# A change to a kernel

A Trainium2 kernel in Tile. Each change is traced through the code before it is run; then its result is given, and at the end why.

## The inputs

From the reference program:

~~~python
D_MODEL = 1024
BATCH = 1
SEQ = 512
DEPTH = 1
HG_HEADS = 8
HG_DK = 128
HG_DV = D_MODEL // HG_HEADS
HG_CHUNK = 32
NSA_HEADS = 8
NSA_GROUPS = 2
NSA_REP = NSA_HEADS // NSA_GROUPS
NSA_DK = 128
NSA_DV = 128
CMP_BLOCK = 32
CMP_STRIDE = 16
CMP_HIDDEN = 128
SLC_BLOCK = 64
SLC_TOPK = 16
WINDOW = 512
Q_BLOCK = 64
FORCE_SCORE = 1e4
REL_BUCKETS = 32
REL_MAX_DIST = 128
N_GROUPS = 4
EXP_PER_GROUP = 8
N_EXPERTS = N_GROUPS * EXP_PER_GROUP
TOPK_IN_GROUP = 2
D_EXPERT = D_MODEL // 2
MOE_BLOCK = 128
ALPHA = (2 * DEPTH) ** 0.25
BETA = (8 * DEPTH) ** -0.25
SPLITS = (HG_HEADS * HG_DK, HG_HEADS * HG_DK, HG_HEADS * HG_DV, HG_HEADS * HG_DV,
          NSA_HEADS * NSA_DK,
          NSA_GROUPS * NSA_DK, NSA_GROUPS * NSA_DV,
          NSA_GROUPS * NSA_DK, NSA_GROUPS * NSA_DV,
          NSA_GROUPS * NSA_DK, NSA_GROUPS * NSA_DV,
          3 * NSA_HEADS, D_MODEL, D_MODEL)
D_IN = sum(SPLITS)
kernel_name = 'hybrid_hgrn2_nsa_hmoe_block'
~~~

The reference program's inputs, by name, type and shape:

~~~text
x: float32 [1, 512, 1024]
c: float32 [1, 1024]
ada_w: float32 [1, 1024, 6144]
ada_b: float32 [1, 6144]
w_in: float32 [1, 1024, 8728]
b_in: float32 [1, 8728]
hg_lb_logits: float32 [2, 1024]
hg_norm_w: float32 [1, 1024]
cmp_pos_k: float32 [1, 32, 128]
cmp_w1_k: float32 [1, 4096, 128]
cmp_b1_k: float32 [1, 128]
cmp_w2_k: float32 [1, 128, 128]
cmp_pos_v: float32 [1, 32, 128]
cmp_w1_v: float32 [1, 4096, 128]
cmp_b1_v: float32 [1, 128]
cmp_w2_v: float32 [1, 128, 128]
rel_bias: float32 [8, 32]
w_br_hg: float32 [1, 1024, 1024]
w_br_nsa: float32 [1, 1024, 1024]
w_out: float32 [1, 1024, 1024]
ln1_g: float32 [1, 1024]
ln1_b: float32 [1, 1024]
router_grp_w: float32 [1, 1024, 4]
router_grp_b: float32 [1, 4]
router_exp_w: float32 [1, 1024, 32]
router_exp_b: float32 [1, 32]
exp_w1: float32 [1, 32, 1024, 512]
exp_w3: float32 [1, 32, 1024, 512]
exp_w2: float32 [1, 32, 512, 1024]
ln2_g: float32 [1, 1024]
ln2_b: float32 [1, 1024]
~~~

## The kernel

This version passes the check below. Parts that the changes do not touch are left out, as marked.

~~~python
import math
from contextlib import ExitStack
import numpy as np
import concourse.bass as bass
import concourse.tile as tile
from concourse import mybir
from concourse.bass import ds
from concourse._compat import with_exitstack
import concourse._compat as _compat
def _warn_once_fixed(msg, *args, **kwargs):
    pass
_compat.warn_once_per_call_stack = _warn_once_fixed
_compat.log.warn_once_per_call_stack = _warn_once_fixed
try:
    import concourse.bass as _b
    _b.log.warn_once_per_call_stack = _warn_once_fixed
except Exception:
    pass
F32 = mybir.dt.float32
F32R = mybir.dt.float32r
BF = mybir.dt.bfloat16
I32 = mybir.dt.int32
U32 = mybir.dt.uint32
AF = mybir.ActivationFunctionType
OP = mybir.AluOpType
AX = mybir.AxisListType
T, D = 512, 1024
NT = T // 128
KT = D // 128
HQ, HF, HI, HG, NQ = 0, 1024, 2048, 3072, 4096
KC, VC, KS, VS, KW, VW, NG, MGH, MGN = 5120, 5376, 5632, 5888, 6144, 6400, 6656, 6680, 7704
D_IN = 8728
NEG = -1e30
ALPHA = 2 ** 0.25
NE, FE = 32, 512
NOV = 20
SCALE = 128 ** -0.5
C_ID, C_TRI, C_IOTA, C_VAL, C_N = 0, 128, 256, 512, 513
# ... lines 39 to 55 left out
LOADS = [4, 4, 4, 4]
LN_D1, LN_D2 = 9000, 4500
MOD_F = 2
MOD_G = 2
SMALL = (8, 9)
PS_B = [0, 0]
SPREAD = [1, 1, 1, 13]
GK = 5
ORDER = [7, 0, 8, 1, 9, 2, 3, 4, 5, 6, 10]
ATT_D0, ATT_D1, ATT_D3 = 2500, [4500, 5000, 6500, 8000], 1300
CLOSE = [(0, "VV"), (2, "AVP"), (3, "AVP"), (1, "VV"), (4, "AVP"), (6, "AVP"), (5, "VV"), (7, "VV")]
class Weave:
    def __init__(self, cap=2):
        self.clk = 0.0
        self.cap = cap
        self.active = []
        self.pending = []
        self.done = set()
    def spawn(self, name, gen):
        self.pending.append((name, gen))
    def background(self, name, gen):
        self.active.append([self.clk, name, gen])
        self.cap += 1
    def fill(self):
        while len(self.active) < self.cap and self.pending:
            name, gen = self.pending.pop(0)
            self.active.append([self.clk, name, gen])
    def step(self, s):
        try:
            d = next(s[2])
            s[0] = self.clk + (d or 0.0)
        except StopIteration:
            self.active.remove(s)
            self.done.add(s[1])
            if s[1] == "late":
                self.cap -= 1
    def poll(self):
        while True:
            self.fill()
            ready = [s for s in self.active if s[0] <= self.clk]
            if not ready:
                return
            self.step(ready[0])
    def upto(self, name, there):
        while not there() and name not in self.done:
            while all(s[1] != name for s in self.active):
                name_, gen = self.pending.pop(0)
                self.active.append([self.clk, name_, gen])
            s = next(s for s in self.active if s[1] == name)
            self.clk = max(self.clk, s[0])
            self.step(s)
    def drain(self, names=None):
        while True:
            self.fill()
            left = {s[1] for s in self.active} | {n for n, _ in self.pending}
            if not left or (names is not None and not left & set(names)):
                return
            s = min(self.active, key=lambda x: x[0])
            self.clk = max(self.clk, s[0])
            self.step(s)
@with_exitstack
def hybrid_kernel(ctx, tc, a, out, dbg=None, stop=None):
    nc = tc.nc
    dbg = dbg or {}
    def probe(name, ap):
        if name in dbg:
            nc.gpsimd.dma_start(dbg[name], ap)
    ctx.enter_context(tc.manual_schedule())
    cp = ctx.enter_context(tc.tile_pool(name="cp", bufs=1))
    big = ctx.enter_context(tc.tile_pool(name="big", bufs=1))
    pp = ctx.enter_context(tc.tile_pool(name="pp", bufs=1, space=bass.MemoryType.PSUM))
    dr = ctx.enter_context(tc.tile_pool(name="dr", bufs=1, space=bass.MemoryType.DRAM))
    W = Weave()
    def Q(name, dt=F32):
        return big.tile([128, 1024], dt, name=name, tag="Q", bufs=36)
    def S(name, dt=F32):
        return big.tile([128, 512], dt, name=name, tag="S", bufs=24)
    def PS(name):
        return pp.tile([128, 512], F32, name=name, tag="ps", bufs=8)
    def small(name, w, dt=F32, bufs=2, tag=None):
        return cp.tile([128, w], dt, name=name, tag=tag or name, bufs=bufs)
    V, A, P_, PE = nc.vector, nc.scalar, nc.gpsimd, nc.tensor
# ... lines 138 to 151 left out
    def tr(o, i, idn):
        W.clk += 107
        PE.transpose(o, i, idn)
# ... lines 155 to 161 left out
    cst = cp.tile([128, C_N], F32, name="cst")
    A.dma_start(cst, a["cst"])
    A.preload_act_table_set("natural_log_exp_and_others")
    rows = S("rows")[:, 0:128]
    P_.dma_start(rows[0:52, :], a["b_in"][0, 0:6656].rearrange("(r p) -> r p", p=128))
# ... lines 167 to 180 left out
    ones = cp.tile([128, 128], F32, name="ones")
    V.memset(ones, 1.0)
    eps = cp.tile([128, 2], F32, name="eps")
# ... lines 184 to 198 left out
    def sigmoid(dst, src, nbias):
        A.activation(dst, src, AF.Exp, bias=nbias, scale=-1.0)
        A.activation(dst, dst, AF.Ln, bias=1.0)
        A.activation(dst, dst, AF.Exp, scale=-1.0)
# ... lines 203 to 207 left out
        def __init__(self, view, c0, n=256, kt=KT, raw=False, early=False):
            self.view, self.c0, self.n, self.kt, self.raw, self.early = view, c0, n, kt, raw, early
            self.kp = {128: 8, 256: 4, 280: 2}[n]
            self.np = kt // self.kp
            self.w, self.h, self.l = [], [], []
        def fetch1(self):
            kp, n, j = self.kp, self.n, len(self.w)
            w = Q("wst")[:, :kp * n].rearrange("p (k n) -> p k n", k=kp)
            nc.sync.dma_start(w, self.view[:, j * kp:(j + 1) * kp, self.c0:self.c0 + n])
            self.w.append(w)
        def fetch(self):
            while len(self.w) < self.np:
                self.fetch1()
        def split1(self, sub=None):
            kp, n, j = self.kp, self.n, len(self.h)
            wh = Q("wh", F32R)[:, :kp * n].rearrange("p (k n) -> p k n", k=kp)
            wl = Q("wl", F32R)[:, :kp * n].rearrange("p (k n) -> p k n", k=kp)
            if self.early:
                P_.tensor_mul(self.w[j], self.w[j], g1b[:, None, self.c0:self.c0 + n].to_broadcast([128, kp, n]))
            A.activation(wh, self.w[j], AF.Copy)
            (sub or V).tensor_sub(wl, self.w[j], wh.bitcast(F32))
            self.h.append(wh)
            self.l.append(wl)
        def split(self):
            while len(self.h) < self.np and not self.raw:
                self.split1()
        def H(self, k, c, m):
            return self.h[k // self.kp][:, k % self.kp, c:c + m]
        def L(self, k, c, m):
            return self.l[k // self.kp][:, k % self.kp, c:c + m]
    def three_k(ps, lh, ll, rh, rl, k, kt=KT):
        for j, (l, r) in enumerate(((lh, rh), (lh, rl), (ll, rh))):
            mm(ps, l(k), r(k), start=k == 0 and j == 0, stop=k == kt - 1 and j == 2)
    def proj_T(b, c, ps, sh=None, sl=None, ks=range(KT)):
        for k in ks:
            three_k(ps, lambda k: b.H(k, c, 128), lambda k: b.L(k, c, 128), sh or hh, sl or hl, k)
            if k % 2 == 1:
                yield
    def proj_tok(b, ps, i, sh=None, sl=None, n=None):
        sh, sl, n = sh or hh, sl or hl, n or b.n
        for k in range(KT):
            three_k(ps, lambda k: sh(k)[:, i * 128:(i + 1) * 128], lambda k: sl(k)[:, i * 128:(i + 1) * 128],
                    lambda k: b.H(k, 0, n), lambda k: b.L(k, 0, n), k)
            if k % 4 == 3:
                yield
    g1b = None
    def halves(name):
        q = [Q(name, F32R).rearrange("p (k t) -> p k t", k=2) for _ in range(4)]
        return lambda k: q[k // 2][:, k % 2, :]
# ... lines 257 to 275 left out
        for i, (b, body, pre) in enumerate(jobs):
# ... lines 277 to 291 left out
    def ada_fetch(c):
        t = []
        for s in range(2):
            u = []
            for j in range(2):
                w = Q("adaw").rearrange("p (k n) -> p k n", k=4)
                nc.sync.dma_start(w, ada[:, 4 * j:4 * j + 4, s * 1024 + c * 256:s * 1024 + (c + 1) * 256])
                u.append(w)
            t.append(u)
        adw.append(t)
# ... lines 302 to 314 left out
    cT = cp.tile([128, KT], F32, name="cT")
    ce = small("ce", KT, bufs=1)
    modb = cp.tile([128, 2, 8], F32, name="modb")
    def c_silu():
        sigmoid(ce, prow[:, 16:24], 0.0)
        V.tensor_mul(cT, ce, prow[:, 16:24])
        V.tensor_copy(modb[:, 0, :], prow[:, 0:8])
        V.tensor_scalar(modb[:, 1, :], prow[:, 8:16], 1.0, None, op0=OP.add)
    xT = [Q("xT").rearrange("p (k t) -> p k t", k=2) for _ in range(4)]
    stats = {}
    def x_norm(i):
        mv, rs = stats[i]
        V.scalar_tensor_tensor(rs[:, 1:2], mv[:, 0:1], -1.0, rs[:, 0:1], op0=OP.mult, op1=OP.mult)
        A.activation(xt[i], xt[i], AF.Identity, bias=rs[:, 1:2], scale=rs[:, 0:1])
    def x_transposed(i):
        for k4 in range(2):
            pt = PS("pxT")
            for k in range(4):
                tr(pt[:, k * 128:(k + 1) * 128], xt[i][:, (4 * k4 + k) * 128:(4 * k4 + k + 1) * 128], ident)
            src = pt.rearrange("p (k t) -> p k t", k=4)
            V.tensor_copy(xT[2 * k4][:, :, i * 128:(i + 1) * 128], src[:, 0:2])
            A.activation(xT[2 * k4 + 1][:, :, i * 128:(i + 1) * 128], src[:, 2:4], AF.Copy)
# ... lines 337 to 346 left out
    colT = cp.tile([128, 94], F32, name="colT")
    V.tensor_copy(colT, prow2[:, :94])
    b1k, b1v = colT[:, 92:93], colT[:, 93:94]
    ncolT = cp.tile([128, 68], F32, name="ncolT")
    V.tensor_scalar(ncolT, colT[:, :68], -1.0, None, op0=OP.mult)
    def bcol(off):
        j = off // 128 if off < 6656 else 52 + (off - MGH) // 128
        return colT[:, j:j + 1]
    def nbcol(off):
        j = off // 128 if off < 6656 else 52 + (off - MGH) // 128
        return ncolT[:, j:j + 1]
    hh = halves("hh")
    hl = halves("hl")
    modc = cp.tile([128, 2, 8], F32, name="modc")
# ... lines 361 to 366 left out
    def modulation(c):
        for k in range(4):
            for s in range(2):
                for j in range(2):
                    r = 64 * s + 32 * j
                    mm(pg[r:r + 32, 0:256], cT[:, 4 * j + k:4 * j + k + 1].to_broadcast([128, 32]), adw[c][s][j][:, k, :],
                       k == 0, k == 3, pos=(0, r))
        V.tensor_copy(mrow, pg[:, 0:256])
# ... lines 375 to 406 left out
    lb = cp.tile([128, 8], F32, name="lb")
    omlb = cp.tile([128, 8], F32, name="omlb")
    nomlb = cp.tile([128, 8], F32, name="nomlb")
# ... lines 410 to 420 left out
    mod_d = dr.tile([1, 4096], F32, name="mod_d")
# ... lines 422 to 446 left out
    ext_d = dr.tile([8, 640], F32, name="ext_d")
    ext2_d = dr.tile([8, 128, 640], F32, name="ext2_d")
# ... lines 449 to 457 left out
        def bkc(c, n, rows):
            j, o = divmod(c, 512)
            return bk[j][0:rows, o:o + n]
# ... lines 461 to 472 left out
    kcmp = cp.tile([128, 2, 32], F32, name="kcmp")
    V.memset(kcmp[:, :, 31:32], 0.0)
    vcmp = cp.tile([96, 2, 128], F32R, name="vcmp")
# ... lines 476 to 531 left out
    def key_out(ps, col, g, b):
        t = S("kf")
        V.tensor_scalar(t, ps, bcol(col + g * 128), None, op0=OP.add)
        s_ = slice(b * 512, (b + 1) * 512)
        o = g * 256 + b * 128
        A.activation(kTh[g][:, s_], t, AF.Copy)
        V.tensor_sub(kTl[g][:, s_], t, kTh[g][:, s_].bitcast(F32))
        A.activation(k0h[:, o:o + 128], kTh[g][:, b * 512:b * 512 + 128].bitcast(F32), AF.Copy)
        V.tensor_copy(k0l[:, o:o + 128], kTl[g][:, b * 512:b * 512 + 128].bitcast(F32))
# ... lines 541 to 545 left out
    def kw_job(b):
        for g in range(2):
            ps = PS("pk2")
            yield from proj_T(b, g * 128, ps)
            key_out(ps, KW, g, 1)
    vh = [Q("vth", F32R).rearrange("p (i d) -> p i d", i=NT) for _ in range(2)]
    vl = [Q("vtl", F32R).rearrange("p (i d) -> p i d", i=NT) for _ in range(2)]
    gts = cp.tile([128, NT, 24], F32, name="gts")
    def row_bias(col, n, name="hib"):
        bb = small(name, 280, bufs=1)
        P_.dma_start(bb[:, :n], a["b_in"][0:1, col:col + n].to_broadcast([128, n]))
        return bb
    def vs_job(col, q):
        def body(b):
            bb = row_bias(col, b.n)
            for i in range(NT):
                ps = PS("pvs")[:, :b.n]
                yield from proj_tok(b, ps, i)
                t = S("vf")
                V.tensor_add(t[:, :b.n], ps, bb[:, :b.n])
                A.activation(vh[q][:, i, :], t[:, 0:256], AF.Copy)
                V.tensor_sub(vl[q][:, i, :], t[:, 0:256], vh[q][:, i, :].bitcast(F32))
                if b.n > 256:
                    sigmoid(gts[:, i, :], t[:, 256:280], 0.0)
# ... lines 570 to 597 left out
    on = [Q("on").rearrange("p (k t) -> p k t", k=2) for _ in range(4)]
# ... lines 599 to 691 left out
    def hi_job(p):
        def body(b):
            bb = row_bias(HI + p * 256, 256)
            q = Q("v").rearrange("p (i d) -> p i d", i=NT)
            vpair[p] = q
            for i in range(NT):
                ps = PS("pv")[:, 0:256]
                yield from proj_tok(b, ps, i)
                V.tensor_add(q[:, i, :], ps, bb[:, 0:256])
        return body
    def sig_job(p, off, store):
        def body(b):
            for j in range(2):
                h = 2 * p + j
                ps = PS("psg")
                yield from proj_T(b, j * 128, ps)
                t = S("sg")
                sigmoid(t, ps, nbcol(off + h * 128))
                store[h] = t
                if off == HF:
                    hgrn_gates(h)
        return body
    def q_job(p):
        def body(b):
            for j in range(2):
                h = 2 * p + j
                ps = PS("pq")
                yield from proj_T(b, j * 128, ps)
                t = S("qin")
                V.scalar_tensor_tensor(t, ps, bcol(HQ + h * 128), gates[h][0], op0=OP.add, op1=OP.mult)
                pqs[h] = t
                W.spawn(f"hg{p}", hgrn(h))
        return body
    def c4(t):
        return t.rearrange("p (i c j) -> p i c j", i=NT, c=4)
    def bc32(f):
        return f.rearrange("p i c -> p (i c)").rearrange("p (n o) -> p n o", o=1).to_broadcast([128, 16, 32])
    def c16(t):
        return t.rearrange("p (n j) -> p n j", j=32)
# ... lines 731 to 734 left out
        A.activation(lf, sig, AF.Ln, bias=lb[:, h:h + 1], scale=omlb[:, h:h + 1])
# ... lines 736 to 741 left out
        A.activation(bb, bb, AF.Exp, scale=-1.0)
# ... lines 743 to 809 left out
        A.activation(ss, ss, AF.Ln, bias=eps[:, 1:2], scale=1.0 / 128)
        A.activation(ss, ss, AF.Exp, scale=-0.5)
# ... lines 812 to 830 left out
    def on_split(hp):
        th, tl = Q("onh", F32R).rearrange("p (k t) -> p k t", k=2), Q("onl", F32R).rearrange("p (k t) -> p k t", k=2)
        A.activation(th, on[hp], AF.Copy)
        V.tensor_sub(tl, on[hp], th.bitcast(F32))
        onq[hp] = (th, tl)
        for j in range(2):
            probe(f"on{2 * hp + j}", on[hp][:, j, :])
        return
        yield
    def row_bc(name, ap):
        r = Q(name)
        P_.dma_start(r, ap.to_broadcast([128, 1024]))
        return r
    sm2 = cp.tile([128, 2, 8], F32, name="sm2")
    br = cp.tile([128, 36], F32, name="br")
    sel36 = cp.tile([128, 36], F32, name="sel36")
    V.tensor_add(sel36, ident[:, 0:36], ident[:, 64:100])
    l1g = l1b = wr = bfs = None
    def prep():
# ... lines 850 to 864 left out
        V.scalar_tensor_tensor(g1b, g1b, 1.0, gb, op0=OP.add, op1=OP.add)
# ... lines 866 to 869 left out
        V.tensor_tensor(wsv, wr, sm2[:, 0, :].rearrange("p (k o) -> p k o", o=1).to_broadcast([128, 8, 36]), op=OP.mult)
        V.tensor_reduce(wsh[:, 288:324].rearrange("p (n o) -> p n o", o=1), wsv.rearrange("p k n -> p n k"), axis=AX.X, op=OP.add)
        V.tensor_tensor(wr, wr, sm2[:, 1, :].rearrange("p (k o) -> p k o", o=1).to_broadcast([128, 8, 36]), op=OP.mult)
        V.memset(pk0[:, 288:320], 0.0)
# ... lines 874 to 886 left out
    def pair_jobs(p):
        return [(Block(wview, HI + p * 256), hi_job(p), None),
                (Block(wview, HF + p * 256), sig_job(p, HF, sigs), None),
                (Block(wview, HG + p * 256), sig_job(p, HG, sgs), None),
                (Block(wview, HQ + p * 256), q_job(p), None)]
    def spawn_job(f):
        def body(b):
            f()
            yield
        return (None, body, None)
# ... lines 897 to 904 left out
    def gate_job(off, ft0):
        def body(b):
            for j in range(2):
                ps = PS("pmg")
                yield from proj_T(b, j * 128, ps)
                t = S("sgm")
                sigmoid(t, ps, nbcol(off + (ft0 + j) * 128))
                sgm[off, ft0 + j] = t
        return body
# ... lines 914 to 942 left out
    def x_rows(i):
        zs[i] = Q("z")
        l1st[i] = small("l1st", 24)
        A.dma_start(zs[i], x2[i * 128:(i + 1) * 128, :])
    def out_piece(b, i, q, width):
        z, o = zs[i], q * 256 % width
        if o == 0:
            out_ps[i] = PS("pyo")[:, 0:width]
        py = out_ps[i]
        yield from proj_tok(b, py[:, o:o + 256], i, mh, ml)
        if o + 256 == width:
            s_ = slice(q * 256 + 256 - width, q * 256 + 256)
            j = q * 256 // width
            V.scalar_tensor_tensor(z[:, s_], z[:, s_], ALPHA, py, op0=OP.mult, op1=OP.add)
            V.bn_stats(l1st[i][:, 6 * j:6 * j + 6], z[:, s_])
    out_ps = {}
# ... lines 959 to 973 left out
    gi = cp.tile([128, NT, 8], U32, name="gi")
    ei = cp.tile([128, NT, 8], U32, name="ei")
# ... lines 976 to 979 left out
    ef = cp.tile([128, 2, NT], F32, name="ef")
    pos = cp.tile([128, 2, NT], F32, name="pos")
    acc, xhh, xhl = [], [], []
    prk = PS("prk")
    lk = cp.tile([128, 7, 2, NT], F32, name="lk")
    capt, bst, far, ob, oslots, slots, slots0 = (lk[:, j] for j in range(7))
    hots0 = [S("pm", F32R).rearrange("p (i s) -> p i s", i=2) for _ in range(2)]
    pgx0, stage = [], {i: 0 for i in range(NT)}
    def gather_first(tiles, ks=range(8)):
        if not pgx0:
            pgx0.extend(PS("pgx").rearrange("p (k s) -> p k s", k=2) for _ in range(4))
        for k in ks:
            for i in tiles:
                for j, x in enumerate((xhh, xhl)):
                    mm(pgx0[k // 2][:, k % 2, :], x[i][:, k * 128:(k + 1) * 128], hots0[i // 2][:, i % 2, :],
                       i == 0 and j == 0 and k % 2 == 0, i == NT - 1 and j == 1 and k % 2 == 1)
    def ln(i, z, st):
# ... lines 997 to 1034 left out
        A.activation(ac, z, AF.Copy, scale=ALPHA)
# ... lines 1036 to 1071 left out
        V.tensor_tensor(t2, oh2[:, :, i, :], o[:, None, :].to_broadcast([128, 2, 32]), op=OP.mult)
        V.tensor_reduce(pos[:, :, i:i + 1], t2, axis=AX.X, op=OP.add)
        f_, s0 = far[:, :, i], slots0[:, :, i]
        V.tensor_scalar(f_, pos[:, :, i], 64.0, 1e5, op0=OP.is_ge, op1=OP.mult)
# ... lines 1076 to 1080 left out
    def expert_rows(name, e):
        if isinstance(e, int):
            return a[name][0, e].rearrange("(p k) n -> p (k n)", p=128)
        return a[name][0][ds(e, 1)].rearrange("e (p k) n -> p (e k n)", p=128)
# ... lines 1085 to 1148 left out
    cw = cp.tile([128, 2, NT], F32, name="cw")
# ... lines 1150 to 1154 left out
    def rel_to(src, off):
        rel = small("rel", 8, bufs=4).rearrange("p (c i) -> p c i", c=2)
        V.tensor_scalar(rel, src, off, None, op0=OP.subtract)
        return rel
    def one_hots(rels):
        pm_ = [S("pm", F32R).rearrange("p (i s) -> p i s", i=2) for _ in range(2)]
        for i in range(NT):
            for j, rel in enumerate(rels):
                o = pm_[i // 2][:, i % 2, j * 128:(j + 1) * 128]
                te = small("te", 128)
                V.tensor_scalar(te, iota[:, 0:128], rel[:, 0, i:i + 1], None, op0=OP.is_equal)
                V.scalar_tensor_tensor(o, iota[:, 0:128], rel[:, 1, i:i + 1], te, op0=OP.is_equal, op1=OP.add)
        return pm_, len(rels)
    def gather(ph_):
# ... lines 1169 to 1179 left out
        return xe
    V.tensor_reduce(gs, eg, axis=AX.X, op=OP.add)
    V.tensor_scalar(den, dd, 1.0, None, op0=OP.add)
    V.tensor_mul(den, den, gs)
# ... lines 1184 to 1188 left out
    ovf = cp.tile([128, 64], F32, name="ovf")
    ovi = cp.tile([128, 64], I32, name="ovi")
    def rank_experts():
# ... lines 1192 to 1200 left out
        V.tensor_tensor(big2, key[:, None, :].to_broadcast([128, 32, 32]),
                        key.rearrange("p (e o) -> p e o", o=1).to_broadcast([128, 32, 32]), op=OP.is_gt)
        V.tensor_reduce(rk.rearrange("p (e o) -> p e o", o=1), big2, axis=AX.X, op=OP.add)
        V.tensor_tensor(big2, rk[:, None, :].to_broadcast([128, 32, 32]),
                        iota[:, 0:32].rearrange("p (e o) -> p e o", o=1).to_broadcast([128, 32, 32]), op=OP.is_equal)
        V.tensor_tensor(big2, big2, iota[:, None, 0:32].to_broadcast([128, 32, 32]), op=OP.mult)
        V.tensor_reduce(ovf[:, 0:32].rearrange("p (j o) -> p j o", o=1), big2, axis=AX.X, op=OP.add)
        V.tensor_copy(ovi[:, 0:32], ovf[:, 0:32])
        return srt
    def place_experts(srt):
        key, rk, base, cap_, t6, cnt, need, incl, st0, t5 = (srt[:, 32 * j:32 * j + 32] for j in range(10))
        t1 = S("t1")[:, :256].rearrange("p (c i e) -> p c i e", c=2, i=NT)
        def look(dst, table):
            V.tensor_tensor(t1, oh2, table[:, None, None, :].to_broadcast([128, 2, NT, 32]), op=OP.mult)
            V.tensor_reduce(dst.rearrange("p c (i o) -> p c i o", o=1), t1, axis=AX.X, op=OP.add)
        V.tensor_scalar(cap_, rk, 2.0, 64.0, op0=OP.is_lt, op1=OP.mult)
        V.tensor_scalar(t6, rk, 12.0, 32.0, op0=OP.is_lt, op1=OP.mult)
        V.tensor_add(cap_, cap_, t6)
        V.tensor_scalar(t6, rk, 28.0, 32.0, op0=OP.is_ge, op1=OP.mult)
        V.scalar_tensor_tensor(cap_, cap_, 32.0, t6, op0=OP.add, op1=OP.add)
        V.tensor_scalar(base, rk, 64.0, 128.0, op0=OP.mult, op1=OP.add)
        V.scalar_tensor_tensor(base, rk, 128.0, base, op0=OP.mult, op1=OP.min)
        V.tensor_scalar(t6, rk, 32.0, 512.0, op0=OP.mult, op1=OP.add)
        V.tensor_tensor(base, base, t6, op=OP.min)
        look(bst, base)
        look(capt, cap_)
        V.tensor_tensor(far, pos, capt, op=OP.is_ge)
        V.tensor_add(slots, bst, pos)
        V.scalar_tensor_tensor(slots, far, 1e5, slots, op0=OP.mult, op1=OP.add)
        probe("slots", slots)
        V.tensor_sub(t5, cnt, cap_)
        V.tensor_scalar(need, t5, 0.0, None, op0=OP.is_gt)
# ... lines 1233 to 1237 left out
        V.scalar_tensor_tensor(oslots, ob, 128.0, pos, op0=OP.mult, op1=OP.add)
# ... lines 1239 to 1244 left out
        V.tensor_copy(ovf[:, 32:33], incl[:, 31:32])
        V.tensor_reduce(ovf[:, 33:33 + NOV].rearrange("p (j o) -> p j o", o=1), le, axis=AX.X, op=OP.add)
        V.tensor_copy(ovi[:, 32:33 + NOV], ovf[:, 32:33 + NOV])
    def weighted(rel):
        pw = S("pw").rearrange("p (i s) -> p i s", i=NT)
        tw = S("tw").rearrange("p (i s) -> p i s", i=NT)
        for i in range(NT):
            V.tensor_scalar(pw[:, i, :], iota[:, 0:128], rel[:, 0, i:i + 1], cw[:, 0, i:i + 1], op0=OP.is_equal, op1=OP.mult)
            V.tensor_scalar(tw[:, i, :], iota[:, 0:128], rel[:, 1, i:i + 1], cw[:, 1, i:i + 1], op0=OP.is_equal, op1=OP.mult)
        V.tensor_add(pw, pw, tw)
        return pw
    def unit_mm(ps, lhs, n0, ws, rhs, nk):
        m = 128 // len(ws)
        for k in range(nk):
            for x in range(len(ws)):
                mm(ps[m * x:m * x + m, :], lhs(k)[:, n0 + m * x:n0 + m * x + m], rhs(ws[x], k), k == 0, k == nk - 1,
                   pos=(0, m * x) if m < 128 else None)
    def k1(w, k):
        t = w[k // 2]
        return t[k % 2] if isinstance(t, list) else t[:, (k % 2) * 512:(k % 2 + 1) * 512]
    def up(xe, n0, ws, rhs=k1, mid=None):
        lhs = lambda k: xe[k // 2][:, k % 2, :]
        p1 = PS("p1")
        unit_mm(p1, lhs, n0, ws["exp_w1"], rhs, 8)
        s1 = S("s1")
        A.activation(s1, p1, AF.Silu)
        if mid:
            mid()
        p3 = PS("p3")
        unit_mm(p3, lhs, n0, ws["exp_w3"], rhs, 8)
        V.tensor_mul(s1, s1, p3)
        return s1
    def down_lhs(act, pw):
        at_ = PS("pat")
        for ft in range(4):
            tr(at_[:, ft * 128:(ft + 1) * 128], act.rearrange("p (q f) -> p f q", f=4)[:, ft, :], ident)
        aT = S("aT").rearrange("p (f s) -> p f s", f=4)
        A.activation(aT, at_.rearrange("p (f s) -> p f s", f=4), AF.Copy)
        ptw = PS("ptw")
        for i in range(NT):
            tr(ptw[:, i * 128:(i + 1) * 128], pw[:, i, :], ident)
        cs_ = small("cs", 1)
        pT = S("pT", F32R)
        A.activation(act, ptw, AF.Copy, accum_out=cs_)
        V.tensor_scalar(pT, ptw, 0.0, None, op0=OP.not_equal)
        return aT, pT, cs_
    def weighted_halves(py, cs_, c0, n):
        y = S("y")[:, 0:n]
        V.scalar_tensor_tensor(y, py, cs_, g2b[c0 // 512][:, c0 % 512:c0 % 512 + n], op0=OP.mult, op1=OP.mult)
        yh, yl = S("yh", F32R)[:, 0:n], S("yl", F32R)[:, 0:n]
        A.activation(yh, y, AF.Copy)
        V.tensor_sub(yl, y, yh.bitcast(F32))
        return yh, yl
    def down(act, ws, pw, rhs=k1, mid=None):
        aT, pT, cs_ = down_lhs(act, pw)
        if mid:
            mid()
        pys = [PS("py") for _ in range(2)]
        m = 128 // len(ws["exp_w2"])
        for k in range(4):
            for half in range(2):
                for x, w in enumerate(ws["exp_w2"]):
                    mm(pys[half][m * x:m * x + m, :], aT[:, k, m * x:m * x + m], rhs(w, 2 * k + half), k == 0, k == 3,
                       pos=(0, m * x) if m < 128 else None)
        ys = [weighted_halves(pys[half], cs_, half * 512, 512) for half in range(2)]
        return pT, ys
    def combine(pT, ys):
        for i in range(NT):
            for half in range(2):
                yh, yl = ys[half]
                pc_ = PS("pcb")
                mm(pc_, pT[:, i * 128:(i + 1) * 128], yh, True, False)
                mm(pc_, pT[:, i * 128:(i + 1) * 128], yl, False, True)
                s_ = slice(half * 512, (half + 1) * 512)
                V.tensor_add(acc[i][:, s_], acc[i][:, s_], pc_)
    def ev(r):
        return nc.sync.value_load(ovi[0:1, r:r + 1], min_val=0, max_val=NE - 1)
    def overflow():
        ocnt = cp.tile([128, 1], F32, name="ocnt")
        V.memset(ocnt, 0.0)
        nonlocal S
        s_ring, half = S, {}
        def s_loop(name, dt=F32):
            if name not in ("ow", "xe", "pm"):
                return s_ring(name, dt)
            if name in half:
                return half.pop(name)
            q = Q(name, dt)
            half[name] = q[:, 512:1024]
            return q[:, 0:512]
        S = s_loop
        with tc.For_i(0, nblk, 1) as jb:
            ex = nc.sync.value_load(ovi[0:1, ds(jb + 33, 1)], min_val=0, max_val=NE - 1)
            rel = rel_to(oslots, ocnt)
            V.tensor_scalar(ocnt, ocnt, 128.0, None, op0=OP.add)
            pw = weighted(rel)
            xe = gather(one_hots([rel]))
            ow = [S("ow") for _ in range(2)]
            def stream(name):
                def get(k):
                    w = ow[k % 2]
                    nc.sync.dma_start(w, expert_rows(name, ex)[:, k * 512:(k + 1) * 512])
                    return w
                return get
            act = up(xe, 0, {n: [stream(n)] for n in ("exp_w1", "exp_w3")}, lambda w, k: w(k))
            combine(*down(act, {"exp_w2": [stream("exp_w2")]}, pw, lambda w, h: w(h)))
            for i in range(NT):
                V.tensor_reduce(sums[:, i, 0:3], acc[i][:, 0:768].rearrange("p (q n) -> p q n", q=3), axis=AX.X, op=OP.add)
                squares(i, 0)
        S = s_ring
    hots = None
    units = [-2, -1] + ORDER
    todo, nblk, srt = [], None, None
    ws = w_first
    for n, u in enumerate(units):
        pw = weighted(rels.pop(u))
        if n == 0:
            srt = rank_experts()
        if n == 4:
            nblk = nc.values_load_multi_w_load_instructions(
                ovi[0:1, 32:33], min_val=0, max_val=NOV - 1,
                skip_runtime_bounds_check_because="a sum of fewer blocks than NOV")[1][0]
        def add_up():
            while todo:
                combine(*todo.pop(0))
        last = n + 1 == len(units)
        act = up(xe, (n % 2) * 128, ws, mid=add_up if last else None)
        if last:
            break
        v_ = units[n + 1]
        if v_ < 0:
            es = (2, 3)
        elif v_ < 2:
            es = (ev(v_),)
        elif v_ < 7:
            es = (ev(2 * v_ - 2), ev(2 * v_ - 1))
        else:
            es = tuple(ev(4 * v_ - 16 + x) for x in range(4))
        w_now, quarters = ws, n + 2 == len(units)
        ws = load_unit(es, quarters=quarters)
        if n > 1:
            add_up()
        nxt = units[n + 1:n + 3] if n % 2 == 1 else []
        def to_come():
            nonlocal hots
            if n == 0:
                place_experts(srt)
            if nxt:
                for x in nxt:
                    rels[x] = rel_to(slots, 128.0 * x)
                hots = one_hots([rels[x] for x in nxt])
        todo.append(down(act, w_now, pw, mid=to_come))
        if nxt:
            xe = gather(hots)
    w_now = ws
    l2g = row_bc("l2g", a["ln2_g"])
    l2b = row_bc("l2b", a["ln2_b"])
    aT, pT, cs_ = down_lhs(act, pw)
    l3 = cp.tile([128, NT, 6], F32, name="l3")
    sums = cp.tile([128, NT, 4], F32, name="sums")
    sqs = cp.tile([128, NT, 2], F32, name="sqs")
    sq = S("sq")
    nsh = cp.tile([128, NT], F32, name="nsh")
    def squares(i, half):
        A.activation(sq, acc[i][:, half * 512:(half + 1) * 512], AF.Square, bias=nsh[:, i:i + 1],
                     accum_out=sqs[:, i, half:half + 1])
    def quarter_up(q):
        py = PS("py")[:, 0:256]
        m = 128 // len(w_now["exp_w2"])
        for k in range(4):
            for x, w in enumerate(w_now["exp_w2"]):
                t = w[q][:, k * 256:(k + 1) * 256] if q > 1 else w[k // 2][:, k % 2 * 512 + q * 256:k % 2 * 512 + q * 256 + 256]
                mm(py[m * x:m * x + m, :], aT[:, k, m * x:m * x + m], t, k == 0, k == 3,
                   pos=(0, m * x) if m < 128 else None)
        return py
    def quarter_add(q, y, i):
        pc_ = PS("pcb")[:, 0:256]
        for j, t in enumerate(y):
            mm(pc_, pT[:, i * 128:(i + 1) * 128], t, j == 0, j == 1)
        z = acc[i][:, q * 256:(q + 1) * 256]
        V.tensor_tensor_reduce(out=z, in0=z, in1=pc_, scale=1.0, scalar=0.0, op0=OP.add, op1=OP.add,
                               accum_out=sums[:, i, q:q + 1])
    def norm_scales(t2):
        V.scalar_tensor_tensor(l3[:, t2, 1], sqs[:, t2, 1], 1.0 / D, l3[:, t2, 5], op0=OP.mult, op1=OP.add)
        A.activation(l3[:, t2, 2], l3[:, t2, 1], AF.Ln, bias=eps[:, 0:1])
        A.activation(l3[:, t2, 2], l3[:, t2, 2], AF.Exp, scale=-0.5)
        V.scalar_tensor_tensor(l3[:, t2, 3], l3[:, t2, 0], -1.0, l3[:, t2, 2], op0=OP.mult, op1=OP.mult)
    def close(i, half, how):
        s_ = slice(half * 512, (half + 1) * 512)
        z = acc[i][:, s_]
        if how == "VV":
            V.scalar_tensor_tensor(z, z, l3[:, i, 0:1], l2g[:, s_], op0=OP.subtract, op1=OP.mult)
            V.scalar_tensor_tensor(z, z, l3[:, i, 2:3], l2b[:, s_], op0=OP.mult, op1=OP.add)
        else:
            A.activation(z, z, AF.Identity, bias=l3[:, i, 3:4], scale=l3[:, i, 2:3])
            (V if how[1] == "V" else P_).tensor_mul(z, z, l2g[:, s_])
            (V if how[2] == "V" else P_).tensor_add(z, z, l2b[:, s_])
        nc.sync.dma_start(out[0, i * 128:(i + 1) * 128, s_], z)
    def quarter_y(q, py):
        return weighted_halves(py, cs_, q * 256, 256)
    py = quarter_up(0)
    y = quarter_y(0, py)
    py = quarter_up(1)
    for q in range(3):
        if q == 2:
            squares(0, 0)
            squares(1, 0)
        y, y_ = quarter_y(q + 1, py), y
        for i in range(NT):
            quarter_add(q, y_, i)
        if q < 2:
            py = quarter_up(q + 2)
        if q == 0:
            V.tensor_scalar(nsh, sums[:, :, 0], -1.0 / 256, None, op0=OP.mult)
    squares(2, 0)
    squares(3, 0)
    overflow()
    A.preload_act_table_set("natural_log_exp_and_others")
    V.tensor_reduce(l3[:, :, 4:5], sums[:, :, 0:3], axis=AX.X, op=OP.add)
    for i in range(NT):
        quarter_add(3, y, i)
    V.tensor_add(l3[:, :, 0], sums[:, :, 3], l3[:, :, 4])
    V.scalar_tensor_tensor(l3[:, :, 2], l3[:, :, 0], 1.0 / D, nsh, op0=OP.mult, op1=OP.add)
    V.tensor_mul(l3[:, :, 2], l3[:, :, 2], l3[:, :, 2])
    V.scalar_tensor_tensor(l3[:, :, 5], sqs[:, :, 0], 1.0 / D, l3[:, :, 2], op0=OP.mult, op1=OP.subtract)
    V.tensor_scalar(l3[:, :, 0], l3[:, :, 0], 1.0 / D, None, op0=OP.mult)
    for i in (0, 1):
        squares(i, 1)
    norm_scales(slice(0, 2))
    for i in (2, 3):
        squares(i, 1)
    for j, (piece, how) in enumerate(CLOSE):
        if j == 1:
            norm_scales(slice(2, 4))
        close(piece // 2, piece % 2, how)
_INS = ['x', 'c', 'ada_w', 'ada_b', 'w_in', 'b_in', 'hg_lb_logits', 'hg_norm_w',
        'cmp_pos_k', 'cmp_w1_k', 'cmp_b1_k', 'cmp_w2_k', 'cmp_pos_v', 'cmp_w1_v', 'cmp_b1_v', 'cmp_w2_v',
        'rel_bias', 'w_br_hg', 'w_br_nsa', 'w_out', 'ln1_g', 'ln1_b',
        'router_grp_w', 'router_grp_b', 'router_exp_w', 'router_exp_b',
        'exp_w1', 'exp_w3', 'exp_w2', 'ln2_g', 'ln2_b']
def kernel(**inputs):
    import numpy as _np
    import concourse.bacc as _bacc
    import concourse.tile as _tile
    from concourse import mybir as _mybir
    from concourse.bass_utils import run_bass_kernel_spmd as _run
    nc = _bacc.Bacc("TRN2", target_bir_lowering=False, num_devices=1)
    arrays, args = {}, {}
    for name, x in [(n, inputs[n]) for n in _INS] + list(const_arrays().items()):
        x = _np.ascontiguousarray(x)
        arrays[f"in_{name}_dram"] = x
        args[name] = nc.dram_tensor(f"in_{name}_dram", x.shape, _mybir.dt.from_np(x.dtype), kind="ExternalInput").ap()
    out = nc.dram_tensor("out_0_dram", (1, T, D), F32, kind="ExternalOutput").ap()
    with _tile.TileContext(nc) as tc:
        hybrid_kernel(tc, args, out)
    r = _run(nc, [arrays], core_ids=[0])
    return r.results[0]["out_0_dram"]
~~~

## The check

Each version is built for the chip and then run in the instruction-level simulator with its race detector on. The run must end, and the outputs must be finite and agree with the reference within bounds. A version can fail by a data race, a semaphore race, a deadlock, NaN or inf, wrong values, a read of memory that it has not written, or a refusal by the build. The simulator fills memory that was never written with NaN and refuses most reads of bytes that still belong to an earlier tile. Tile gives a tile its slot at its first write; tiles of one tag take their slots in the order in which the code first writes them, while other ready work may be reordered; a deadlock over slots is found when the kernel is built.

## Change 1, to the kernel above

~~~diff
--- before.py
+++ after.py
@@ -1442,27 +1442,20 @@
         nc.sync.dma_start(out[0, i * 128:(i + 1) * 128, s_], z)
     def quarter_y(q, py):
         return weighted_halves(py, cs_, q * 256, 256)
-    py = quarter_up(0)
-    y = quarter_y(0, py)
-    py = quarter_up(1)
-    for q in range(3):
+    for q in range(4):
+        py = quarter_up(q)
+        y = quarter_y(q, py)
+        if q == 3:
+            overflow()
+            A.preload_act_table_set("natural_log_exp_and_others")
+            V.tensor_reduce(l3[:, :, 4:5], sums[:, :, 0:3], axis=AX.X, op=OP.add)
         if q == 2:
-            squares(0, 0)
-            squares(1, 0)
-        y, y_ = quarter_y(q + 1, py), y
+            for i in range(NT):
+                squares(i, 0)
         for i in range(NT):
-            quarter_add(q, y_, i)
-        if q < 2:
-            py = quarter_up(q + 2)
+            quarter_add(q, y, i)
         if q == 0:
             V.tensor_scalar(nsh, sums[:, :, 0], -1.0 / 256, None, op0=OP.mult)
-    squares(2, 0)
-    squares(3, 0)
-    overflow()
-    A.preload_act_table_set("natural_log_exp_and_others")
-    V.tensor_reduce(l3[:, :, 4:5], sums[:, :, 0:3], axis=AX.X, op=OP.add)
-    for i in range(NT):
-        quarter_add(3, y, i)
     V.tensor_add(l3[:, :, 0], sums[:, :, 3], l3[:, :, 4])
     V.scalar_tensor_tensor(l3[:, :, 2], l3[:, :, 0], 1.0 / D, nsh, op0=OP.mult, op1=OP.add)
     V.tensor_mul(l3[:, :, 2], l3[:, :, 2], l3[:, :, 2])
~~~

### Trace

**Step 1. The diff, hunk by hunk.**
- The prologue is removed: `py = quarter_up(0)`, `y = quarter_y(0, py)`, `py = quarter_up(1)`. It touched tag `ps` (one bank each) and tag `S` (`y`, `yh`, `yl`).
- `for q in range(3)` becomes `for q in range(4)`, with `py = quarter_up(q)` and `y = quarter_y(q, py)` at its head. The second name `y_` disappears.
- At `q == 3`, `overflow()`, the table preload and the reduce into `l3[:, :, 4:5]` move inside the loop, ahead of the adds.
- At `q == 2`, `squares(i, 0)` runs for all four `i`; before, two ran there and two ran after the loop.
- `quarter_add(q, y, i)` uses the current `y`. The trailing fourth-quarter adds and the late `squares` calls are removed.
- No shape, tag or semaphore is written by hand; waits come from the tile dependencies.

**Step 2. Does each add receive the product of its own quarter?**
Old order:
- Before the loop: up0, y0, up1.
- Trip 0: y1, add0 with y0, up2, `nsh`.
- Trip 1: y2, add1 with y1, up3.
- Trip 2: squares of rows 0 and 1, y3, add2 with y2.
- After the loop: squares of rows 2 and 3, overflow, add3 with y3.

New order:
- Trip 0: up0, y0, add0 with y0, `nsh`.
- Trip 1: up1, y1, add1 with y1.
- Trip 2: up2, y2, four squares, add2 with y2.
- Trip 3: up3, y3, overflow, preload, reduce, add3 with y3.

`quarter_add(q, y, i)` targets `acc[i][:, q * 256:(q + 1) * 256]`, and `quarter_y(q, py)` takes `g2b` columns from `q * 256`. Both use the same `q`, so each pair matches. The index range 0 to 3 covers columns 0 to 1023 once.

**Step 3. Are `nsh` and `acc` ready for the squares?**
`squares(i, 0)` reads `acc[i][:, 0:512]` with `bias=nsh[:, i:i + 1]`. The write of `nsh` comes at the end of trip 0, from `sums[:, :, 0]`, whose four entries add0 has filled through `accum_out=sums[:, i, q:q + 1]`. Columns 0 to 511 are finished by add0 and add1, in trips 0 and 1. The squares of trip 2 come after both. add2 writes columns 512 to 767, which the squares do not read. Rows 2 and 3 are squared earlier than before, but over the same two finished quarters, so their values are the same when no overflow block runs.

**Step 4. Does the overflow loop still see and leave the right state?**
The loop runs `combine`, which adds into all 1024 columns, then recomputes `sums[:, i, 0:3]` from columns 0 to 767 and calls `squares(i, 0)`. Three complete quarters must stand before it. At trip 3 add0, add1 and add2 are all emitted, and add3 is not. That is the old state at the call.

With zero blocks, `sums` keeps the three values from the adds and `sqs` those of trip 2. With blocks, both are rewritten. The reduce `l3[:, :, 4:5]` then reads `sums[:, :, 0:3]` after the loop, as required. add3 afterwards covers the overflow contribution in columns 768 to 1023, because it sums over `z` plus the PSUM product. `sums[:, :, 3]` is written only by add3 and is read by the later `tensor_add`. Closed.

**Step 5. Is `y3` overwritten by the loop?**
The fourth `yh` and `yl` are written before `overflow()` and read after it by `mm(pc_, pT[...], t, ...)`. Inside the loop, `down` makes its own `yh`, `yl` and `pT`. In `overflow`, `act` and `pw` are locals, and `combine(*down(...))` passes its own `pT`. The outer `pT` and `y` are not rebound. The outer tiles still have readers after the loop, so their slots are not released for it. They were carried across the loop in the old order too.

**Step 6. Tag `S`: can the order of first writes block a slot?**
First writes, old: y0, y1, y2 (three tiles each), then `sq` at its first `squares` call, then y3. New: y0, y1, y2, `sq`, y3. In trip 2 the call `quarter_y(2, py)` precedes `squares`, and y3 follows in trip 3, so the sequence is identical. Of the tiles allocated in the printed lines, those live at loop entry are `sq`, `pT` and the fourth `yh` and `yl`: four of 24. `aT` ends at up3, before the loop.

One iteration first writes 11 `S` tiles: `pw`, `tw`, `s1`, `aT`, `pT`, and two triples of `y`, `yh`, `yl`. The names `ow`, `xe` and `pm` go to tag `Q`. Four held and eleven transient make 15 of 24, counting printed lines only. Fewer product tiles overlap in the new order, since y0 need not wait beside y1.

**Step 7. Tag `ps`: eight banks.**
Old: py0, py1, four `pcb`, py2, four, py3, four. New: py0, four `pcb`, py1, four, py2, four, py3. Both make 16 tiles before the loop. Each `pcb` is read by `quarter_add` right after its two matmuls, and each `py` by the `scalar_tensor_tensor` of `weighted_halves`. No tile needs a later one in order to be released, and no `py` stays unread at loop entry. Does a reused bank bring a conflict? Tile orders a new tile's write behind the release of the old one, and two live tiles never share a bank, so PE writing while VectorE reads one bank does not arise.

**Step 8. Accumulation flags.**
`mm(py[...], ..., k == 0, k == 3, ...)` places groups in column positions `m * x`. With four weights these are separate 32-partition quadrants. The Trainium skill's PSUM page says that the bits of one quadrant are independent of another's in the same bank. `quarter_add` opens one group of two matmuls. Neither body changes, and moving them between whole groups splits no group.

**Step 9. Weights and tag `Q`.**
`quarter_up` reads `w_now["exp_w2"]`, where `q > 1` uses `w[q]` and otherwise `w[k // 2]`. All four calls still precede `overflow()`, so the weight tiles are finished before the loop claims its `Q` tiles. `load_unit`, which fills them, is left out, but the indices used are the same. Reads of `w[2]` and `w[3]` come later in the order, never before their loads.

**Step 10. Activation tables and leftovers.**
The preload still follows `overflow()`, which uses `AF.Silu`, and still precedes `norm_scales`, which uses `Ln` and `Exp`. Between them the new order has the VectorE reduce and add3, neither of which needs an activation. `Copy` and `Square` before the loop keep their place relative to any table switch. No later line reads `y_`, and `py` has no later reader. Each `tensor_tensor_reduce` still has one PSUM input.

**Step 11. Forecast.**
The change undoes a software pipeline: TensorE now prepares a quarter directly before its use, which costs overlap but leaves every value the same. The riskiest access is add3 reading the fourth `yh` and `yl` after the overflow loop. It is closed by `y = quarter_y(q, py)` standing before `overflow()` in the same trip, with separate tiles inside `down`. The second risk, `squares` for all rows in trip 2, is closed by the `nsh` write of trip 0. No fault was found; the version should pass.

Verdict before the run: it passes the check (chance of passing: 95 in 100).

### Result

The version passed the check.

## Why change 1 passed

A near version deadlocked:

~~~text
DeadlockException: Deadlock detected!
Tile pgx_10988 (needed by I-10939, BassTileLoopBlock from kernel.py::1336) is waiting for a slot of tag 'ps' of pool 'pp' (bufs=8); only 1 of that tag's slots is held (by py_10920), but this control-flow block can't start until as many are free as its body uses.
If the tiles on a line above must be live at the same time, raise bufs= for their tag or give some of them another tag.
  line 1491, in kernel: with _tile.TileContext(nc) as tc:
~~~

From that version to this one:

~~~diff
--- before.py
+++ after.py
@@ -1445,9 +1445,9 @@
     for q in range(4):
         py = quarter_up(q)
+        y = quarter_y(q, py)
         if q == 3:
             overflow()
             A.preload_act_table_set("natural_log_exp_and_others")
             V.tensor_reduce(l3[:, :, 4:5], sums[:, :, 0:3], axis=AX.X, op=OP.add)
-        y = quarter_y(q, py)
         if q == 2:
             for i in range(NT):
~~~

The easiest place to break was `overflow()` inside trip 3. Its loop takes `ps` tiles for `p1`, `p3`, `pat`, `ptw`, two `py` and eight `pcb`: 14 per trip without `gather`, whose lines are left out, on a tag with `bufs=8`.

The near version's message states the deciding rule: the control-flow block "can't start until as many are free as its body uses". There `overflow()` stood between `py = quarter_up(q)` and `y = quarter_y(q, py)`. The last `py` still had its reader after the loop, so its slot could not be released before the loop, and the loop could not start. One held slot, `py_10920`, sufficed, so the body counts for all eight.

Here `y = quarter_y(q, py)` precedes `overflow()`. `weighted_halves` reads `py` into `y`, `yh`, `yl` on tag `S`, so no bank stays held at loop entry. The earlier `pcb` tiles have been read by their adds. The fourth quarter crosses the loop in SBUF.

The values hold too: each `quarter_add(q, y, i)` uses its own quarter, `nsh` is written in trip 0 before the squares of trip 2, and add3 still follows the loop.

On a chip. No chip run of this version is shown, and a pass in the simulator leaves that open.

The trace in hindsight. The forecast was right. Step 7 decided it with "no `py` stays unread at loop entry"; its 16 tiles recount in both orders. It did not state the block-start rule that makes this fatal otherwise, and the last step ranked the `yh`/`yl` reads first.

Step 10 is false in "Between them the new order has the VectorE reduce and add3, neither of which needs an activation": `squares(0, 1)` and `squares(1, 1)`, with `AF.Square`, also stand before the first `norm_scales`, as they did in the earlier version.

Step 6's "four of 24" rests on left-out lines: where `g2b` is allocated is not printed. Its 11 per iteration recounts in the printed lines; those of `gather` are left out. Step 9 rests on `load_unit` for the loads. The pass settles the slot doubts for the build.

To carry over. Under `manual_schedule()`, when a `For_i` body is moved among tiles of a tag it can fill, list the tiles of that tag written before the loop that its body does not use and check that each one's last reader also stands before it; one such PSUM tile read only afterwards blocks the loop.
